# A change to a kernel

A Trainium2 kernel in raw Bass. Each change is traced through the code before it is run; then its result is given, and at the end why.

## The inputs

From the reference program:

~~~python
D_MODEL = 1024
BATCH = 1
SEQ = 1024
DEPTH = 1
HEAD_DIM = 64
N_HEADS = 8
N_KV_HEADS = 2
GQA_GROUP = N_HEADS // N_KV_HEADS
ATTN_WIDTH = N_HEADS * HEAD_DIM
KV_WIDTH = N_KV_HEADS * HEAD_DIM
POOL_WIDTH = D_MODEL // 2
POOL_WINDOWS = (2, 4, 8, 16)
N_POOL_GROUPS = len(POOL_WINDOWS)
POOL_GROUP_DIM = POOL_WIDTH // N_POOL_GROUPS
MAX_POOL_WINDOW = max(POOL_WINDOWS)
IN_WIDTH = ATTN_WIDTH + 2 * KV_WIDTH + POOL_WIDTH
MIX_WIDTH = ATTN_WIDTH + POOL_WIDTH
WINDOW = 128
BLOCK = 128
ROT_DIM = HEAD_DIM // 4
ROPE_THETA = 500000.0
D_FF = 4 * D_MODEL
N_MOD = 6
EPS = 1e-6
MAX_START = 1024
kernel_name = "hybrid_swa_sink_pool_adaln_block"
_drawn_inputs = setup_inputs
def setup_inputs(seed: int = 0) -> dict:
    key = jax.random.key(seed)
    ks = jax.random.split(key, 20)
    f32 = jnp.float32
    nrm = lambda k, shape, s: jax.random.normal(k, shape, f32) * s
    x = nrm(ks[0], (BATCH, SEQ, D_MODEL), 1.0)
    c = nrm(ks[1], (BATCH, D_MODEL), 1.0)
    start = jax.random.randint(ks[2], (BATCH, 1), 0, MAX_START, dtype=jnp.int32)
    positions = (start + jnp.arange(SEQ, dtype=jnp.int32)[None, :]).astype(jnp.int32)
    return {
        "x": x,
        "c": c,
        "positions": positions,
        "w_ada": nrm(ks[3], (DEPTH, D_MODEL, N_MOD * D_MODEL), 0.5 * D_MODEL ** -0.5),
        "b_ada": nrm(ks[4], (DEPTH, N_MOD * D_MODEL), 0.01),
        "norm1_g": 1.0 + nrm(ks[5], (DEPTH, D_MODEL), 0.05),
        "w_in": nrm(ks[6], (DEPTH, D_MODEL, IN_WIDTH), D_MODEL ** -0.5),
        "q_norm_g": 1.0 + nrm(ks[7], (DEPTH, HEAD_DIM), 0.05),
        "k_norm_g": 1.0 + nrm(ks[8], (DEPTH, HEAD_DIM), 0.05),
        "attn_sinks": nrm(ks[9], (DEPTH, N_HEADS), 0.5),
        "pool_w": nrm(ks[10], (DEPTH, N_POOL_GROUPS, POOL_GROUP_DIM, POOL_GROUP_DIM), POOL_GROUP_DIM ** -0.5),
        "pool_scale": 1.0 + nrm(ks[11], (DEPTH, POOL_WIDTH), 0.1),
        "w_o": nrm(ks[12], (DEPTH, MIX_WIDTH, D_MODEL), MIX_WIDTH ** -0.5),
        "norm2_g": 1.0 + nrm(ks[13], (DEPTH, D_MODEL), 0.05),
        "w_mlp_in": nrm(ks[14], (DEPTH, D_MODEL, D_FF), D_MODEL ** -0.5),
        "w_mlp_out": nrm(ks[15], (DEPTH, D_FF, D_MODEL), D_FF ** -0.5),
    }
def setup_inputs(seed=0):
    import zlib
    import numpy as np
    out = dict(_drawn_inputs(seed))
    spreads = {}
    factors = {'b_ada': 3.505,
     'norm1_g': 5.162,
     'q_norm_g': 8.0,
     'k_norm_g': 8.0,
     'attn_sinks': 200.0,
     'pool_scale': 2.726,
     'norm2_g': 7.256}
    for name, (base, spread) in spreads.items():
        noise = np.random.default_rng([zlib.crc32(name.encode()), seed]).standard_normal(out[name].shape)
        drawn = base * np.exp(spread * noise) if base else spread * noise
        out[name] = __import__('jax').numpy.asarray(drawn.astype(out[name].dtype))
    for name, factor in factors.items():
        out[name] = (out[name] * factor).astype(out[name].dtype)
    return out
~~~

## The kernel

This version passes the check below. Parts that the changes do not touch are left out, as marked.

~~~python
from contextlib import ExitStack
import concourse.bass as bass
import numpy as np
from concourse import mybir
P = 128
F32 = mybir.dt.float32
F32R = mybir.dt.float32r
BF16 = mybir.dt.bfloat16
I32 = mybir.dt.int32
ALU = mybir.AluOpType
ACT = mybir.ActivationFunctionType
AX_X = mybir.AxisListType.X
HEAD_DIM = 64
POOL_WINDOWS = (2, 4, 8, 16)
# ... lines 15 to 18 left out
MAX_WINDOW = max(POOL_WINDOWS)
# ... lines 20 to 33 left out
def build(nc, x, c, positions, w_ada, b_ada, norm1_g, w_in, q_norm_g, k_norm_g, attn_sinks,
# ... lines 35 to 39 left out
    PW = pool_scale.shape[1]
    AW = NH * HEAD_DIM
    KVW = (IN - AW - PW) // 2
    NKV = KVW // HEAD_DIM
    G = NH // NKV
    NP = pool_w.shape[1]
    NT = S // P
# ... lines 47 to 50 left out
    BAND = P + MAX_WINDOW
# ... lines 52 to 54 left out
    assert NT == 8 and KD == 8 and G == 4 and NKV == 2 and NP == 4 and D == 1024
# ... lines 56 to 62 left out
    with ExitStack() as ctx:
        def sem(name):
            return ctx.enter_context(nc.semaphore(name))
        def sb(name, shape, dt=F32):
            return ctx.enter_context(nc.sbuf_tensor(name, shape, dt))
        KB = 1024
        def over(name, shape, at, dt=F32):
            with ExitStack() as hold:
                if at:
                    hold.enter_context(nc.sbuf_tensor(name + "_below", [P, at // 4], F32))
                return hold.enter_context(nc.sbuf_tensor(name, shape, dt))
# ... lines 74 to 96 left out
        AT_SLOTS, AT_RAW, AT_ACC, AT_R, AT_H, AT_TOP = 0, 32 * KB, 48 * KB, 52 * KB, 132 * KB, 196 * KB
        slots = over("slots", [P, NT, D], AT_SLOTS)
        raw = over("raw", [P, RING, 1024], AT_RAW)
        acc = over("acc", [P, D], AT_ACC)
        with ExitStack() as mix_ctx:
            mix_ctx.enter_context(nc.sbuf_tensor("below_mix", [P, AT_R // 4], F32))
# ... lines 103 to 114 left out
            pr = mb("probs", [P, NKV, G, 2 * P])
            pTh = mb("pT_hi", [P, NKV, 2, G, P], F32R)
            pTl = mb("pT_lo", [P, NKV, 2, G, P], F32R)
            usb = mb("u_rows", [P, 2, PW])
            pooledT = mb("pooledT", [P, PW])
            poolw = mb("pool_w", [P, NP, P])
            band = mb("band", [P, NP, BAND])
            carry = mb("carry", [P, NP, MAX_WINDOW])
            mask = mb("mask", [P, 3 * P])
            gqk = mb("gqk", [P, 2, HEAD_DIM])
            trig = mb("trig", [P, NT, 4, HALF])
            rot = squares[:, AW + KVW:D].rearrange("p (j h a f) -> p j h a f", j=2, a=2, f=HALF)
            junk = pooledT[:, :].bitcast(BF16)
        junk_late = squares[:, 0:D // 2].bitcast(BF16)
        hT1 = over("hT_second", [P, 2, KD, P], AT_R + 123 * KB, F32R)
        woh = over("w_o_hi", [P, KD, D], AT_R, F32R)
        wol = over("w_o_lo", [P, KD, D], AT_R + 32 * KB, F32R)
        g1b = over("g1_rows", [P, D], AT_R + 64 * KB)
        mTh = over("mixT_hi", [P, KD, P], AT_R + 68 * KB, F32R)
        mTl = over("mixT_lo", [P, KD, P], AT_R + 72 * KB, F32R)
        hx = over("hx", [P, D], AT_R + 76 * KB)
        h2F = over("h2T_full", [P, NT, 2, KD, P], AT_H)
# ... lines 137 to 142 stand in the diff
        g2in = over("g2_pieces", [P, D], AT_TOP + 4 * KB)
        w1head = over("w1_head", [P, 2, 2, NK, P], AT_TOP, F32R)
        TF = over("t_sums", [P, 3, NK, HS], AT_SLOTS)
        TL = over("t_sums_lo", [P, 3, NK, HS], AT_SLOTS, F32R)
        TH = over("t_sums_hi", [P, 3, NK, HS], AT_R + 36 * KB, F32R)
        w1op = over("w1_operands", [P, 9, 2, NK, P], AT_R, F32R)
        w1sum = over("w1_sums", [P, 3, NK, P], AT_R + 68 * KB)
        actq_a = over("act_quads_a", [P, 4, HS], AT_R + 60 * KB)
        actq_b = over("act_quads_b", [P, 3, HS], AT_R + 74 * KB)
        upt = over("up_temps", [P, 4, HS], AT_SLOTS + 24 * KB)
        OPS2, RAWS2 = 7, 5
        op2_at = (AT_R, AT_R + 8 * KB, AT_R + 36 * KB, AT_R + 44 * KB, AT_R + 16 * KB, AT_R + 24 * KB, AT_R + 52 * KB)
        op2 = [over(f"down_operands{j}", [P, 2, 2, HS], at, F32R) for j, at in enumerate(op2_at)]
        raw2_at = (AT_RAW, AT_RAW + 8 * KB, AT_SLOTS, AT_SLOTS + 8 * KB, AT_SLOTS + 16 * KB)
        raw2 = [over(f"down_raw{j}", [P, 4, HS], at) for j, at in enumerate(raw2_at)]
        chain = over("w2_sums", [P, NBLK, HS], AT_H)
        yR = over("y_first", [P, 4, HS], AT_H + 32 * KB)
        yU = over("y_second", [P, 4, HS], AT_H + 40 * KB)
        xq = over("x2_quads", [P, 2, 4, HS], AT_H + 48 * KB)
        ytmp = over("y_temps", [P, 2, HS], AT_ACC)
        sb("all_places", [P, 204 * KB // 4])
        act_scr = nc.dram_tensor("act_scratch", [7, NBLK, P, HS], F32, kind="Internal").ap()
        x2_scr = nc.dram_tensor("x2_scratch", [NT, P, D], F32, kind="Internal").ap()
        psum = ctx.enter_context(nc.psum_tensor("psum", [P, 8, 512], F32))
        windows = psum[:, 1:3, 0:2 * BAND].rearrange("p b (g s) -> p b g s", s=BAND)
        def bank(j):
            return psum[:, j, :]
# ... lines 170 to 202 left out
        rows_turned = sem("rows_turned")
        cols_ready = sem("cols_ready")
        exp_c = sem("exp_c")
        angles_ready = sem("angles_ready")
        trig_ready = sem("trig_ready")
        consts_made = sem("consts_made")
        poolw_ready = sem("poolw_ready")
        posf_ready = sem("posf_ready")
        mask_ready = sem("mask_ready")
        mod_summed = sem("mod_summed")
        job_summed = sem("job_summed")
        g1_in = sem("g1_in")
        gate_hi, gate_lo = sem("gate_hi"), sem("gate_lo")
        mod_turned = sem("mod_turned")
        sc1_turned = sem("sc1_turned")
        mod_taken = sem("mod_taken")
        a1_ready = sem("a1_ready")
        wu_hi, wu_lo = sem("wu_hi"), sem("wu_lo")
        wqkv_hi, wqkv_lo = sem("wqkv_hi"), sem("wqkv_lo")
        wo_hi, wo_hi_pool = sem("wo_hi"), sem("wo_hi_pool")
        wo_lo_pool, wo_lo_dve = sem("wo_lo_pool"), sem("wo_lo_dve")
# ... lines 224 to 230 stand in the diff
        q_squared, kv_squared, qk_sums, qk_root = sem("q_squared"), sem("kv_squared"), sem("qk_sums"), sem("qk_root")
        q_gained, k_normed, qk_roped = sem("q_gained"), sem("k_normed"), sem("qk_roped")
        qk_turned, qk_hi, qk_lo = sem("qk_turned"), sem("qk_hi"), sem("qk_lo")
        v_hi, v_lo = sem("v_hi"), sem("v_lo")
        scored, max_ready, exped, den_ready, normed = (sem("scored"), sem("max_ready"), sem("exped"),
                                                       sem("den_ready"), sem("normed"))
        p_turned, pT_hi, pT_lo, pv_done, attn_kept = (sem("p_turned"), sem("pT_hi_ready"), sem("pT_lo_ready"),
                                                      sem("pv_done"), sem("attn_kept"))
        attn_added = sem("attn_added")
        mix_hi, mix_lo = sem("mix_hi"), sem("mix_lo")
        wo_used = sem("wo_used")
        x2_gated = sem("x2_gated")
        x2_ready, x2_squared, x2_root, x2_scaled = sem("x2_ready"), sem("x2_squared"), sem("x2_root"), sem("x2_scaled")
        x2_turned, h2_hi, h2_lo, h2_lo_last = sem("x2_turned"), sem("h2_hi"), sem("h2_lo"), sem("h2_lo_last")
        h2_half = [sem("h2_half0"), sem("h2_half1")]
        g2_in = sem("g2_in")
        act_relu, act_kept = sem("act_relu"), sem("act_kept")
        x2_kept = [sem("x2_kept0"), sem("x2_kept1"), sem("x2_kept2")]
        t_made, t4_made, t3_made, t_hi, t_lo = sem("t_made"), sem("t4_made"), sem("t3_made"), sem("t_hi"), sem("t_lo")
        head_hi, head_lo_pool, head_lo_dve = sem("head_hi"), sem("head_lo_pool"), sem("head_lo_dve")
        head_done, head_relu, head_kept, head_mixed = sem("head_done"), sem("head_relu"), sem("head_kept"), sem("head_mixed")
# ... lines 252 to 353 left out
        class Chain:
            def __init__(self, eng, s, base=0):
                self.eng, self.s, self.n, self.base = eng, s, 0, base
            def step(self, ins):
                ins.then_inc(self.s, 1)
                self.n += 1
            def wait(self):
                self.eng.wait_ge(self.s, self.base + self.n)
# ... lines 362 to 378 left out
        def freed(eng, n):
# ... lines 380 to 385 left out
            elif kind in adaln_jobs:
                eng.wait_ge(job_summed, KD * adaln_jobs.index(kind) + k + 1)
            elif kind == "x":
                eng.wait_ge(x2_ready, k + 1)
            elif kind == "wo":
# ... lines 391 to 422 left out
        def _(sp):
# ... lines 424 to 439 left out
            sp.dma_start(scale_row, pool_scale.to_broadcast([P, PW])).then_inc(params_in, 16)
# ... lines 441 to 488 left out
            def store_quad(b, quad):
                if quad == "A11":
                    sp.wait_ge(c11_kept, kept_count(b))
                elif quad in SQUARES:
# ... lines 493 to 525 left out
            for b in range(HEAD, NBLK):
                if b + 2 < NBLK:
                    load_w1(b + 2)
                elif b + 2 == NBLK:
# ... lines 530 to 576 left out
        def _(act):
# ... lines 578 to 603 left out
            def hi_h(t, h):
                if t >= 3:
                    act.wait_ge(kv_done, t)
                elif t == 2:
                    act.wait_ge(kv_done, 1)
                act.wait_ge(h_half[h], t + 1)
                nc.scalar.copy(hT(t)[0][:, 4 * h:4 * h + 4, :], xh[:, t % 2, 512 * h:512 * h + 512]
                               .rearrange("p (k n) -> p k n", n=P)).then_inc(h_hi, 1)
            def hi_wu(j):
                a = landed(act, ("wu", j))
                nc.scalar.copy(wih[:, 2 * j:2 * j + 2, QKV:IN], a.rearrange("p (k n) -> p k n", k=2)).then_inc(wu_hi, 1)
            def hi_wqkv(k):
                a = landed(act, ("wqkv", k))
                nc.scalar.copy(wih[:, k, 0:QKV], a[:, 0:QKV]).then_inc(wqkv_hi, 1)
# ... lines 618 to 633 left out
            def hi_pT(i, kv):
# ... lines 635 to 637 left out
                for blk in range(1 if i == 0 else 2):
                    nc.scalar.copy(pTh[:, kv, blk, :, :].rearrange("p h q -> p (h q)"), bank(4 + blk)).then_inc(pT_hi, 1)
            def keep_attn(i, kv):
                act.wait_ge(pv_done, 2 * i + kv + 1)
                o, d = attn_bank(i, kv), slice(HEAD_DIM * kv, HEAD_DIM * kv + HEAD_DIM)
                if 1 <= i and in_halves(i - 1):
                    act.wait_ge(attn_added, i)
                ins = nc.scalar.copy(slots[d, i, 0:AW], o[0:HEAD_DIM, :])
                if in_halves(i):
                    ins = nc.scalar.copy(slots[d, i + 1, 0:AW], o[HEAD_DIM:P, :])
# ... lines 648 to 663 left out
            def hi_qk(i):
# ... lines 665 to 667 left out
                for e in range(2):
                    r = slice(64 * e, 64 * e + 64)
                    nc.scalar.copy(qT[r, :, :].rearrange("p (m e) q -> p m e q", e=2)[:, :, e, :],
                                   bank(1)[r, :].rearrange("p (m q) -> p m q", q=P))
                nc.scalar.copy(kT[:, :, 0, i % 2, :],
                               psum[:, 2, 0:NKV * P].rearrange("p (g n) -> p g n", g=NKV)).then_inc(qk_hi, 1)
            def load_exp():
                nc.scalar.activation(small[:, 202:203], rx[:, 2:3], ACT.Exp, scale=0.0)
            def keep_pout(i):
                act.wait_ge(pout_done, i + 1)
                nc.scalar.copy(slots[:, i, D - PW:D], bank(7)).then_inc(pout_kept, 1)
            def hi_wo(k):
                a = landed(act, ("wo", k))
                nc.scalar.copy(woh[:, k, :], a).then_inc(wo_hi, 1)
            def hi_mix(i, h):
                if h == 0:
                    if in_halves(i):
                        act.wait_ge(attn_added, i + 1)
                    else:
                        act.wait_ge(attn_kept, 2 * i + 2)
                else:
                    act.wait_ge(pout_kept, i + 1)
                if i >= 1:
                    act.wait_ge(wo_used, 2 * (i - 1) + h + 1)
                nc.scalar.copy(mTh[:, 4 * h:4 * h + 4, :],
                               slots[:, i, 512 * h:512 * h + 512].rearrange("p (k n) -> p k n", n=P)).then_inc(mix_hi, 1)
            def keep_u(t):
# ... lines 695 to 701 stand in the diff
                    act.wait_ge(qk_sums, t)
                nc.scalar.activation(squares[:, 0:AW], bank(6), ACT.Square).then_inc(q_squared, 1)
            def square_kv(t):
                act.wait_ge(kv_done, t + 1)
                if t >= 1:
                    act.wait_ge(qk_sums, t)
                nc.scalar.activation(squares[:, AW:AW + KVW], psum[:, 3, 0:KVW], ACT.Square).then_inc(kv_squared, 1)
            def hi_v(t):
                if t >= 4:
                    act.wait_ge(pv_done, 2 * (t - 2))
                nc.scalar.copy(vv[:, t % 4, :, 0, :],
                               psum[:, 3, KVW:2 * KVW].rearrange("p (g d) -> p g d", g=NKV)).then_inc(v_hi, 1)
            def keep_pooled(t):
                act.wait_ge(band_done, t + 1)
                if t < 2:
                    act.wait_ge(x_squared, t + 3)
                nc.scalar.copy(pooledT[:, :].rearrange("p (b g s) -> p b g s", b=2, s=P),
                               windows[:, :, :, 0:P]).then_inc(pooled_kept, 1)
            def sines():
                act.wait_ge(angles_ready, 1)
                for j, at in ((1, 0), (2, 0), (0, ANG), (3, ANG)):
# ... lines 723 to 797 left out
            def hi_h2(i, h):
                act.wait_ge(h2_half[h], i + 1)
                nc.scalar.copy(h2T[:, i, 0, 4 * h:4 * h + 4, :], h2F[:, i, 1, 4 * h:4 * h + 4, :]).then_inc(h2_hi, 1)
# ... lines 801 to 807 left out
            def hi_head(b, quad):
# ... lines 809 to 811 left out
                nc.scalar.copy(head_op(b, quad)[:, 0, :, :], w1_quad(b, quad)).then_inc(head_hi, 1)
            def hi_t(x):
# ... lines 814 to 817 left out
                nc.scalar.copy(TH[:, x, :, :], TF[:, x, :, :]).then_inc(t_hi, 1)
            def hi_t3():
                act.wait_ge(t3_made, 1)
                nc.scalar.copy(h2T[:, NK:NT, 0, 0:NK, :], h2F[:, NK:NT, 1, 0:NK, :]).then_inc(t_hi, 1)
# ... lines 822 to 870 left out
            def hi_w1(b, name):
# ... lines 872 to 877 left out
                elif quad in ("A11", "A12"):
# ... lines 879 to 888 left out
                nc.scalar.copy(w1op[:, w1_slot(b, name), 0, :, :], w1_quad(b, quad)).then_inc(w1_hi, 1)
            def keep_first(b):
# ... lines 891 to 895 left out
                nc.scalar.copy(upt[:, 0, :], bank(4 * (b % 2))).then_inc(first_kept, 1)
# ... lines 897 to 908 left out
            def hi_gate_second():
                act.wait_ge(job_summed, 32)
                nc.scalar.copy(g2_hi[:, :], acc[:, :]).then_inc(gate_hi, 1)
# ... lines 912 to 918 left out
            def hi_step(n):
# ... lines 920 to 927 left out
                if step_name(n) == "P7":
                    nc.scalar.copy(o[:, 0, 0, :], r[:, 0, :])
                    nc.scalar.copy(o[:, 0, 1, :], chain[:, n % NBLK, :]).then_inc(op2_hi, 1)
                else:
                    nc.scalar.copy(o[:, 0, :, :], r[:, 0:2, :]).then_inc(op2_hi, 1)
# ... lines 933 to 971 left out
            for b in range(HEAD, NBLK):
                last = b + 1 == NBLK
                for n, name in enumerate(UP_NEXT):
# ... lines 975 to 991 left out
                    elif n not in (1, 6):
                        hi_step((0, 0, 1, 2, 3, 4)[n])
            square_quad(NBLK - 1, "A21")
            for n in range(5, STEPS):
                hi_step(n)
                if n == NBLK + 4:
                    for j in range(4):
                        act.wait_ge(tile_done, 4 * (NBLK - 1) + j + 1)
                        nc.scalar.copy(yR[:, j, :], bank(j)).then_inc(y_first, 1)
        @block.vector
        def _(dve):
# ... lines 1003 to 1007 left out
            own_d.wait()
            own_d.step(v.reciprocal(ctmp, ctmp))
            own_d.wait()
            own_d.step(v.tensor_tensor(silu, cin, ctmp, ALU.mult))
            own_d.wait()
# ... lines 1013 to 1019 left out
            def angles():
# ... lines 1021 to 1027 left out
                own_d.wait()
                own_d.step(v.tensor_scalar(a1_, a0, float(1 / (2 * np.pi)), ROUND_MAGIC, ALU.mult, ALU.add))
                own_d.wait()
                own_d.step(v.tensor_scalar(a2_, a1_, -ROUND_MAGIC, None, ALU.add))
                own_d.wait()
                for part in (TWO_PI_1, TWO_PI_2, TWO_PI_3):
                    own_d.step(v.scalar_tensor_tensor(out=a0, in0=a2_, scalar=-part, in1=a0, op0=ALU.mult, op1=ALU.add))
                    own_d.wait()
                own_d.step(v.tensor_scalar(a0, a0, PI_LIMIT, -PI_LIMIT, ALU.min, ALU.max))
                own_d.wait()
                own_d.step(v.tensor_scalar(a3, a0, -1.0, None, ALU.mult))
                own_d.wait()
                own_d.step(v.tensor_tensor(a3, a3, a0, ALU.max))
                own_d.wait()
                v.tensor_scalar(a1_, a3, -1.0, float(np.pi / 2), ALU.mult, ALU.add).then_inc(angles_ready, 1)
            for n in range(2 * KD):
# ... lines 1044 to 1047 left out
                elif n < 2 * KD - 1:
                    add_piece(acc_sc, ("sc1", n - KD), n - KD, mod_summed)
                else:
                    a = landed(dve, ("sc1", KD - 1))
                    for h in range(2):
                        cut = slice(512 * h, 512 * h + 512)
                        v.scalar_tensor_tensor(out=acc_sc[:, cut], in0=a[:, cut], scalar=silu[:, KD - 1:KD],
                                               in1=acc_sc[:, cut], op0=ALU.mult, op1=ALU.add).then_inc(mod_summed, 1)
# ... lines 1056 to 1067 left out
            def scale_1(h):
                c4 = slice(4 * h, 4 * h + 4)
# ... lines 1070 to 1074 left out
                own_d.wait()
# ... lines 1076 to 1122 left out
            def maxes(i, kv):
                dve.wait_ge(scored, 2 * i + kv + 1)
                w = P if i == 0 else 2 * P
                g = slice(kv * G, kv * G + G)
# ... lines 1127 to 1129 left out
                elif kv == 0:
# ... lines 1131 to 1136 left out
                own_d.wait()
                own_d.step(v.scalar_tensor_tensor(out=mr[:, g], in0=mx[:, g], scalar=-1.0, in1=rq(i)[:, g],
                                                  op0=ALU.mult, op1=ALU.mult))
                own_d.wait()
                own_d.step(v.tensor_tensor(negm[:, g], mr[:, g], nsink[:, g], ALU.min))
                own_d.wait()
                v.tensor_tensor(earg[:, g], sink[:, g], negm[:, g], ALU.add).then_inc(max_ready, 1)
            def dens(i, kv):
                g = slice(kv * G, kv * G + G)
                dve.wait_ge(exped, 2 * i + kv + 1)
                own_d.step(v.tensor_tensor(den[:, g], den[:, g], es[:, g], ALU.add))
                own_d.wait()
# ... lines 1149 to 1151 left out
            def lo_qk(i):
                dve.wait_ge(qk_hi, i + 1)
                for e in range(2):
                    r = slice(64 * e, 64 * e + 64)
                    hi, lo = (qT[rows_, :, :].rearrange("p (m e) q -> p m e q", e=2)[:, :, e, :]
                              for rows_ in (r, slice(64 - 64 * e, 128 - 64 * e)))
# ... lines 1158 to 1164 left out
            def lo_mix(i, h):
                dve.wait_ge(mix_hi, 2 * i + h + 1)
                v.tensor_tensor(mTl[:, 4 * h:4 * h + 4, :],
                                slots[:, i, 512 * h:512 * h + 512].rearrange("p (k n) -> p k n", n=P),
                                mTh[:, 4 * h:4 * h + 4, :].bitcast(F32), ALU.subtract).then_inc(mix_lo, 1)
            def add_carry(t):
                dve.wait_ge(pooled_kept, t + 1)
                c4 = carry[:, :, :].rearrange("p (b g) s -> p b g s", b=2)
                if t >= 1:
                    head = pooledT[:, :].rearrange("p (b g s) -> p b g s", b=2, s=P)[:, :, :, 0:MAX_WINDOW]
                    dve.wait_ge(carry_kept, t)
                    v.tensor_tensor(head, head, c4, ALU.add).then_inc(carry_added, 1)
                    dve.wait_ge(carry_added, t)
                v.tensor_copy(c4, windows[:, :, :, P:BAND]).then_inc(carry_kept, 1)
            def add_job_pieces(pieces):
                for n in pieces:
                    if n >= 1:
                        dve.wait_ge(job_summed, n)
                    if n in (8, 16):
                        dve.wait_ge(mod_turned, n // 8 + 1)
                    add_piece(acc[:, :], (adaln_jobs[n // 8], n % 8), n % 8, job_summed)
# ... lines 1186 to 1191 stand in the diff
                v.tensor_reduce(ssq, squares[:, 0:AW + KVW]
                                .rearrange("p (h d) -> p h d", d=HEAD_DIM), AX_X, ALU.add).then_inc(qk_sums, 1)
            def gain_q(t):
                dve.wait_ge(q_squared, t + 1)
                if t >= 1:
                    dve.wait_ge(qk_turned, t)
                v.tensor_tensor(qkn[:, 0:NH, :], bank(6).rearrange("p (h d) -> p h d", d=HEAD_DIM),
                                bcast(gqk[:, 0, :], 1, NH), ALU.mult).then_inc(q_gained, 1)
            def norm_k(t):
                dve.wait_ge(v_hi, t + 1)
                dve.wait_ge(qk_root, t + 1)
                for e in range(NKV):
                    ins = v.scalar_tensor_tensor(out=qkn[:, NH + 2 * e:NH + 2 * e + 2, :],
                                                 in0=bcast(psum[:, 3, HEAD_DIM * e:HEAD_DIM * (e + 1)], 1, 2),
                                                 scalar=rq(t)[:, NH + e:NH + e + 1], in1=bcast(gqk[:, 1, :], 1, 2),
                                                 op0=ALU.mult, op1=ALU.mult)
                ins.then_inc(k_normed, 1)
                v.tensor_tensor(vv[:, t % 4, :, 1, :],
                                psum[:, 3, KVW:2 * KVW].rearrange("p (g d) -> p g d", g=NKV),
                                vv[:, t % 4, :, 0, :].bitcast(F32), ALU.subtract).then_inc(v_lo, 1)
            def lo_gate_first():
                dve.wait_ge(gate_hi, 1)
                v.tensor_tensor(acc_lo[:, :], acc[:, :], g1_hi[:, :].bitcast(F32), ALU.subtract).then_inc(gate_lo, 1)
            dve.wait_ge(params_in, 16 * 5)
            own_d.step(v.tensor_scalar(nsink, sink, -1.0, None, ALU.mult))
            v.tensor_tensor(poolw[:, :, :].rearrange("p g d -> p (g d)"),
                            poolw[:, :, :].rearrange("p g d -> p (g d)"), scale_row, ALU.mult).then_inc(poolw_ready, 1)
            own_d.step(v.tensor_scalar(gqk[:, 0, :], gqk[:, 0, :], SCALE, None, ALU.mult))
            own_d.wait()
            gain_q(0)
            sum_qk(0)
            angles()
            norm_k(0)
            make_h(2, 0)
            make_h(2, 1)
# ... lines 1227 to 1232 stand in the diff
            lo_qk(0)
            norm_k(1)
            add_job_pieces(late_pieces[1])
            add_carry(1)
            for t in range(2, NT):
                maxes(t - 2, 0)
                if t in (3, 5):
                    dst, m = (b2, SH2) if t == 3 else (a2, SC2)
                    dve.wait_ge(mod_turned, t // 2 + 1)
                    v.tensor_reduce(dst, banks(1).rearrange("p (k n) -> p k n", n=P), AX_X, ALU.add).then_inc(mod_taken, 1)
                    dve.wait_ge(mod_taken, t // 2 + 1)
                    own_d.step(v.tensor_tensor(dst, dst, cols[:, 8 * m:8 * m + 8], ALU.add))
                    own_d.wait()
                    if t == 5:
                        own_d.step(v.scalar_tensor_tensor(out=a2, in0=a2, scalar=1.0, in1=cols[:, 56:64],
                                                          op0=ALU.add, op1=ALU.mult))
                        own_d.wait()
                add_job_pieces(first_pieces[t])
                if t == 2:
                    maxes(0, 1)
                    dens(0, 0)
                    make_h(3, 0)
                    make_h(3, 1)
                    dens(0, 1)
                    add_job_pieces(late_pieces[2])
                else:
                    dens(t - 2, 0)
                    add_job_pieces(between_pieces[t])
                    maxes(t - 2, 1)
                    add_job_pieces(late_pieces[t][:1])
                    lo_qk(t - 1)
                    dens(t - 2, 1)
                    add_job_pieces(late_pieces[t][1:])
                    if t == NT - 1:
# ... lines 1267 to 1272 stand in the diff
                    lo_pT(0, 1)
                gain_q(t)
                if 3 <= t and t + 1 < NT:
                    make_h(t + 1, 1)
                sum_qk(t)
                if t == NT - 1:
                    lo_wo(0)
                if t > 2:
                    lo_pT(t - 2, 1)
                if t + 1 < NT:
                    lo_h(t + 1, 0)
                add_carry(t)
                if t == NT - 1:
                    lo_mix(0, 0)
                if t == 2:
                    lo_h(3, 1)
                norm_k(t)
                if 3 <= t and t + 1 < NT:
                    lo_h(t + 1, 1)
                if t + 1 == NT:
                    lo_wo(1)
# ... lines 1294 to 1357 left out
            def sum_pair(j):
# ... lines 1359 to 1364 left out
                at = slice(j * P, (j + 1) * P)
                b12, b22 = h2F[:, NK + j, 1, 0:NK, :], h2F[:, NK + j, 1, NK:KD, :]
                own_d.step(v.tensor_tensor(TF[:, 0, :, at], b12, f32(h2T[:, j, 0, 0:NK, :]), ALU.subtract))
                own_d.wait()
# ... lines 1369 to 1373 left out
            def sum_fourth():
# ... lines 1375 to 1379 left out
                own_d.wait()
                v.tensor_tensor(t4, t4, f32(h2T[:, 0:NK, 1, NK:KD, :]), ALU.subtract).then_inc(t4_made, 1)
            def sum_third():
# ... lines 1383 to 1385 left out
                own_d.wait()
# ... lines 1387 to 1498 left out
            def sum_step(n):
# ... lines 1500 to 1506 left out
                if name == "P6":
                    dve.wait_ge(up_done, 7 * kept_count(NBLK - 1))
                    own_d.step(v.tensor_tensor(chain[:, f, :], r[:, 1, :], r[:, 2, :], ALU.subtract))
                    own_d.wait()
                    v.tensor_tensor(r[:, 1, :], chain[:, f, :], r[:, 3, :], ALU.add).then_inc(w2_summed, 1)
                elif name == "P5":
                    v.tensor_tensor(r[:, 1, :], r[:, 1, :], r[:, 2, :], ALU.subtract).then_inc(w2_summed, 1)
                else:
                    own_d.step(v.tensor_tensor(r[:, 1, :], r[:, 1, :], chain[:, f, :], ALU.add))
                    own_d.wait()
# ... lines 1517 to 1527 left out
            def gather(n, j):
# ... lines 1529 to 1534 left out
                elif name == "P2":
# ... lines 1536 to 1539 left out
                elif name == "P7":
                    v.tensor_tensor(yR[:, j, :], o, yR[:, j, :], ALU.add).then_inc(y_mixed, 1)
                elif name == "P5":
# ... lines 1543 to 1550 left out
                elif name == "P4":
# ... lines 1552 to 1577 left out
        def _(pool):
            own_p = Chain(pool, own["pool"])
            g = nc.gpsimd
            own_p.step(g.memset(ident[:, :], 0.0))
            own_p.wait()
            g.affine_select(out=ident[:, :], in_=ident[:, :], compare_op=ALU.not_equal, fill=1.0, base=0,
                            pattern=[[-1, P]], channel_multiplier=1).then_inc(ident_made, 1)
            own_p.step(g.memset(mhalf, -0.5))
            pool.wait_ge(ident_made, 2)
            own_p.step(g.memset(mask[:, 0:2 * P], 0.0))
            own_p.wait()
            own_p.step(g.affine_select(out=mask[:, 0:P], in_=mask[:, 0:P], compare_op=ALU.is_gt, fill=MASKED, base=0,
                                       pattern=[[1, P]], channel_multiplier=-1))
            own_p.step(g.affine_select(out=mask[:, P:2 * P], in_=mask[:, P:2 * P], compare_op=ALU.is_ge, fill=MASKED, base=0,
                                       pattern=[[-1, P]], channel_multiplier=1))
            own_p.wait()
            g.tensor_copy(mask[:, 2 * P:3 * P], mask[:, 0:P]).then_inc(mask_ready, 1)
            def band_of(i, cut, base):
                w, n = POOL_WINDOWS[i], cut.shape[1]
                own_p.step(g.affine_select(out=cut, in_=cut, compare_op=ALU.is_ge, fill=0.0, base=base,
                                           pattern=[[1, n]], channel_multiplier=-1))
                own_p.wait()
                own_p.step(g.affine_select(out=cut, in_=cut, compare_op=ALU.is_ge, fill=0.0, base=w - 1 - base,
                                           pattern=[[-1, n]], channel_multiplier=1))
                own_p.wait()
            def less_token(i, n):
                return g.tensor_tensor(band[:, i, 0:n], band[:, i, 0:n], ident[:, 0:n], ALU.subtract)
            def root(dst, src, n, done):
                own_p.step(g.tensor_scalar(dst, src, 1.0 / n, EPS, ALU.mult, ALU.add))
                own_p.wait()
                g.tensor_tensor(dst, dst, mhalf[:, 0:dst.shape[1]], ALU.pow).then_inc(done, 1)
            own_p.step(g.memset(band[:, :, P:BAND], 0.0))
            for i, w in enumerate(POOL_WINDOWS):
                own_p.step(g.memset(band[:, i, 0:P], 1.0 / w))
            own_p.wait()
            for i, w in enumerate(POOL_WINDOWS):
                if i == NP - 1:
                    pool.wait_ge(x_squared, 2)
                    root(rx[:, 0:2], ssx[:, 0:2], D, x_root)
                for s in range(w - 1):
                    own_p.step(g.memset(band[:, i, s:s + 1], float(np.float32(1.0) / np.float32(s + 1))))
                own_p.wait()
                band_of(i, band[:, i, 0:P], 0)
                own_p.step(less_token(i, P))
                own_p.wait()
                own_p.step(g.memset(band[:, i, P:BAND], 1.0 / w))
                own_p.wait()
                band_of(i, band[:, i, P:BAND], P)
            own_p.step(g.tensor_copy(small[:, 200:201], small[:, 164:165]))
            pool.wait_ge(own["pool"], own_p.n)
            g.tensor_copy(small[:, 201:202], small[:, 164:165]).then_inc(consts_made, 1)
            def normalise_last(i, kv):
                pool.wait_ge(den_ready, 2 * i + kv + 1)
                r = slice(kv * G, kv * G + G)
# ... lines 1632 to 1650 left out
            for t in range(NT):
                if t == 1:
                    root_x(3)
                elif 3 <= t and t + 1 < NT:
# ... lines 1655 to 1665 left out
                if t >= 1:
                    pool.wait_ge(k_normed, t)
                root(rq(t), ssq, HEAD_DIM, qk_root)
                if t == 0:
                    pool.wait_ge(params_in, 16 * 5)
                pool.wait_ge(k_normed, t + 1)
                if t == 0:
                    pool.wait_ge(trig_ready, 4)
                part = qkn[:, :, 0:ROT_DIM].rearrange("p h (a f) -> p h a f", a=2)
                for j in range(2):
                    own_p.step(g.tensor_tensor(rot[:, j, :, :, :], part, bcast(trig[:, t, 2 * j:2 * j + 2, :], 1, NHD),
                                               ALU.mult))
                own_p.wait()
                own_p.step(g.tensor_tensor(part[:, :, 0, :], rot[:, 0, :, 0, :], rot[:, 0, :, 1, :], ALU.subtract))
                g.tensor_tensor(part[:, :, 1, :], rot[:, 1, :, 0, :], rot[:, 1, :, 1, :], ALU.add).then_inc(qk_roped, 1)
                if t == 0:
                    pool.wait_ge(band_done, 1)
                    for i, w in enumerate(POOL_WINDOWS):
                        own_p.step(g.memset(band[:, i, 0:w], 1.0 / w))
                        own_p.wait()
                        band_of(i, band[:, i, 0:w], 0)
                        if i + 1 < NP:
                            own_p.step(less_token(i, w))
                            own_p.wait()
                    less_token(NP - 1, POOL_WINDOWS[-1]).then_inc(consts_made, 1)
            def root_x2(i):
                pool.wait_ge(x2_squared, i + 1)
                root(r2[:, i:i + 1], ss2[:, i:i + 1], D, x2_root)
            def lo_h2(i, h):
                pool.wait_ge(h2_hi, 2 * i + h + 1)
                if i >= NK:
                    pool.wait_ge(t_made, 2 * (i - NK) + 2)
                g.tensor_tensor(h2T[:, i, 1, 4 * h:4 * h + 4, :], h2F[:, i, 1, 4 * h:4 * h + 4, :],
                                h2T[:, i, 0, 4 * h:4 * h + 4, :].bitcast(F32), ALU.subtract).then_inc(h2_lo, 1)
            normalise_last(NT - 2, 0)
            wo_lo_made(pool, 5)
            lo_wo(6)
            normalise_last(NT - 2, 1)
            root_x2(0)
            normalise_last(NT - 1, 0)
            lo_h2(0, 0)
            normalise_last(NT - 1, 1)
            lo_h2(0, 1)
            root_x2(1)
            lo_h2(1, 0)
            root_x2(2)
            lo_h2(1, 1)
            def sum_w1(b):
                for j in range(2):
# ... lines 1715 to 1764 left out
        def _(pe):
            mm = nc.tensor.matmul
            def tr(o, i, rows_=P):
                return nc.tensor.transpose(o, i, ident[0:rows_, 0:rows_])
            def three(o, wh, wl, ah, al, first, last, adds=False):
                mm(o, wh, ah, start=first, stop=False, skip_group_check=adds)
                mm(o, wh, al, start=False, stop=False, skip_group_check=adds)
                return mm(o, wl, ah, start=False, stop=last, skip_group_check=adds)
# ... lines 1773 to 1777 left out
            def keep_clock(n, at):
                for _ in range(n):
                    mm(psum[:, at, 0:P], ident[:, :], ident[:, :], start=True, stop=True)
            def column_sum(o, sums, k):
                return mm(o, sums[:, k * P:(k + 1) * P], ones[:, 0:1].bitcast(F32), start=True, stop=True)
# ... lines 1783 to 1801 left out
            def attend(i, kv):
# ... lines 1803 to 1805 left out
                for blk in range(blocks):
# ... lines 1807 to 1809 left out
                    if in_halves(i):
                        v2 = vv[:, s, kv, :, :].rearrange("p h d -> p (h d)")
                        mm(o, v2, hi, start=blk == 0, stop=False)
                        pe.wait_ge(pT_lo, p_blocks(i, kv, blk))
                        ins = mm(o, v2, lo, start=False, stop=blk == blocks - 1)
                        continue
                    mm(o, vv[:, s, kv, 0, :], hi, start=blk == 0, stop=False)
                    mm(o, vv[:, s, kv, 1, :], hi, start=False, stop=False)
                    pe.wait_ge(pT_lo, p_blocks(i, kv, blk))
                    ins = mm(o, vv[:, s, kv, 0, :], lo, start=False, stop=blk == blocks - 1)
                ins.then_inc(pv_done, 1)
            def score(i, kv):
                if kv:
                    pe.wait_ge(max_ready, 2 * i + 1)
                elif i >= 1:
                    pe.wait_ge(pT_lo, p_blocks(i - 1, 1))
                else:
                    pe.wait_ge(h_half[1], 3)
                for h in range(G):
                    w = P if i == 0 else 2 * P
                    o = psum[:, 4 + h // 2, (h % 2) * 256:(h % 2) * 256 + w]
                    for a in range(2):
                        if i == 0:
                            k_ = kT[:, kv, a, 0, :]
                        else:
                            k_ = kT[:, kv, a, :, :].rearrange("p b n -> p (b n)")
# ... lines 1836 to 1843 stand in the diff
                for half in range(2):
                    ks = range(NK * half, NK * half + NK)
                    pe.wait_ge(h_hi, 2 * t + half + 1)
                    for k in ks:
                        mm(bank(0), h[:, k, :], wih[:, k, QKV:IN], start=k == 0, stop=False)
                        mm(bank(0), h[:, k, :], wil[:, k, QKV:IN], start=False, stop=False)
                    pe.wait_ge(h_lo, 2 * t + half + 1)
                    for k in ks:
                        ins = mm(bank(0), l[:, k, :], wih[:, k, QKV:IN], start=False, stop=k == KD - 1)
                ins.then_inc(u_done, 1)
            def pool_out(i):
                if i == 0:
                    pe.wait_ge(poolw_ready, 1)
                if i == 0:
                    pe.wait_ge(pooled_kept, 1)
                else:
                    pe.wait_ge(carry_added, i)
                    pe.wait_ge(pout_kept, i)
                if i >= 2:
                    pe.wait_ge(attn_kept, 2 * (i - 2) + 1)
                for j in range(NP):
                    ins = mm(psum[:, 7, j * P:(j + 1) * P], poolw[:, j, :], pooledT[:, j * P:(j + 1) * P],
                             start=True, stop=True)
                ins.then_inc(pout_done, 1)
            def turn_qk(i):
                pe.wait_ge(qk_roped, i + 1)
                pe.wait_ge(carry_kept, i + 1)
                for m in range(NH // 2):
                    tr(bank(1)[:, m * P:(m + 1) * P], qkn[:, 2 * m:2 * m + 2, :].rearrange("p h d -> p (h d)"))
                for e in range(NKV):
                    ins = tr(psum[:, 2, e * P:(e + 1) * P], qkn[:, NH + 2 * e:NH + 2 * e + 2, :].rearrange("p h d -> p (h d)"))
                ins.then_inc(qk_turned, 1)
            def pool_windows(t):
                pe.wait_ge(u_kept, t + 1)
                if t < 2:
                    pe.wait_ge(consts_made, t + 1)
                if t in (1, 2):
                    pe.wait_ge(qk_lo, t)
                elif t + 1 < NT:
                    pe.wait_ge(h_half[0], t + 2)
# ... lines 1884 to 1892 stand in the diff
            pe.wait_ge(posf_ready, 1)
            tr(psum[:, 4, 0:72], rows[0:72, :], 72).then_inc(rows_turned, 1)
            pe.wait_ge(mod_summed, KD)
            for k in range(KD):
                ins = column_sum(psum[:, k // 4, k % 4:k % 4 + 1], acc, k)
            ins.then_inc(mod_turned, 1)
            turn_x(0)
            pe.wait_ge(cols_ready, 1)
            turn_x(1)
            keep_clock(3, 2)
            for n, fill in ((13, 4), (14, 4), (15, 2)):
                pe.wait_ge(mod_summed, n)
                keep_clock(fill, 2)
            for h in range(2):
                pe.wait_ge(mod_summed, 2 * KD + h)
                for k in range(4):
                    ins = column_sum(psum[:, 2 + h, k:k + 1], acc_sc, 4 * h + k)
                ins.then_inc(sc1_turned, 1)
            pe.wait_ge(mod_taken, 1)
            keep_clock(4, 0)
            def hi_hi(o, k, a, b):
                return mm(o, hT(0)[0][:, k, :], wih[:, k, a:b], start=k == 0, stop=False)
            def lo_hi(o, k, a, b):
                return mm(o, hT(0)[1][:, k, :], wih[:, k, a:b], start=False, stop=False)
            def hi_lo(o, k, a, b):
                return mm(o, hT(0)[0][:, k, :], wil[:, k, a:b], start=False, stop=k == KD - 1)
            def project_u_first():
# ... lines 1920 to 1951 left out
                ins.then_inc(u_done, 1)
# ... lines 1953 to 1981 left out
            for t in range(2, NT):
# ... lines 1983 to 1988 left out
                else:
                    pe.wait_ge(carry_kept, 2)
                    turn_x(3)
                score(t - 2, 1)
                if t in (3, 5):
                    pe.wait_ge(mod_taken, t // 2 + 1)
                if t >= 3:
                    turn_qk(t - 1)
                pe.wait_ge(q_gained, t)
                project(bank(6), 0, AW, t).then_inc(q_done, 1)
                if t == 2:
                    for h in range(2):
                        pe.wait_ge(h_half[h], 4)
                    turn_qk(1)
                elif t + 1 < NT:
                    pe.wait_ge(qk_lo, t)
                    turn_x(t + 1)
                turn_p(t - 2, 0)
                pe.wait_ge(v_lo, t)
                project(psum[:, 3, 0:2 * KVW], AW, QKV, t).then_inc(kv_done, 1)
                turn_p(t - 2, 1)
# ... lines 2010 to 2016 stand in the diff
                pe.wait_ge(qk_lo, t)
                score(t - 1, 0)
                if t + 1 < NT:
                    pool_out(t)
            def project_out(i, k):
                pair = 1 if i % 2 else 6
                if k == 0:
                    if i >= 2:
                        pe.wait_ge(x2_gated, i - 1)
                    elif i == 1:
                        pe.wait_ge(mod_taken, 4)
                    else:
                        pe.wait_ge(q_gained, NT)
                        pe.wait_ge(pout_kept, NT)
                if i == 0:
                    wo_lo_made(pe, k)
                if k % 4 == 0:
                    pe.wait_ge(mix_lo, 2 * i + k // 4 + 1)
                for n in range(2):
                    ins = three(bank(pair + n), mTh[:, k, :], mTl[:, k, :], woh[:, k, 512 * n:512 * n + 512],
                                wol[:, k, 512 * n:512 * n + 512], k == 0, k == KD - 1)
# ... lines 2038 to 2042 left out
            def turn_x2(i, h):
# ... lines 2044 to 2047 left out
                elif h == 1:
                    pe.wait_ge(pT_lo, p_blocks(NT - 1, 1))
                    pe.wait_ge(h2_half[1], i)
                elif i >= 1:
# ... lines 2052 to 2060 left out
            def gate_rows(pair):
                pe.wait_ge(gate_lo, 1)
                for n in range(2):
                    mm(bank(pair + n), ones[:, :], g1_hi[:, 512 * n:512 * n + 512], start=True, stop=False)
                    ins = mm(bank(pair + n), ones[:, :], acc_lo[:, 512 * n:512 * n + 512], start=False, stop=True)
# ... lines 2066 to 2116 left out
            def up_product(b, name):
# ... lines 2118 to 2122 left out
                elif name == "P7":
                    pe.wait_ge(up_mixed, mix_count(b, "U2"))
                elif name == "P3":
                    pe.wait_ge(up_mixed, mix_count(b, "C22"))
                elif b < HEAD + 2:
                    pe.wait_ge(head_relu, max(n + 1 for n, out_ in enumerate(HEAD_OUT) if HEAD_BANK[out_] == o))
                elif name == "P1":
# ... lines 2130 to 2154 left out
            early, late = slice(0, NK), slice(NK, NT)
# ... lines 2156 to 2180 left out
            for b in range(HEAD, NBLK):
                for name in UP_NEXT:
                    up_product(b, name)
                    n = b - HEAD - KD - 2
                    if n in (0, 1) and name == "P6":
# ... lines 2186 to 2188 left out
                        mm(bank(at), ones[:, :], g2_hi[:, HS * n:HS * n + HS], start=True, stop=False)
                        mm(bank(at), ones[:, :], acc_lo[:, HS * n:HS * n + HS], start=False, stop=True).then_inc(mod_turned, 1)
            def down_tile(n, j):
# ... lines 2192 to 2196 left out
                if f == 0:
# ... lines 2198 to 2200 left out
                    elif name == "P6":
                        pe.wait_ge(up_mixed, mix_count(NBLK - 1, "S4"))
                        pe.wait_ge(c11_relu, kept_count(NBLK - 1))
                    elif name == "P2":
# ... lines 2205 to 2207 left out
                cut = slice(j * P, (j + 1) * P)
                three(bank(first + j), o[:, 0, 0, cut], o[:, 1, 0, cut], o[:, 0, 1, :], o[:, 1, 1, :],
# ... lines 2210 to 2238 left out
~~~

## The check

Each version is built for the chip and then run in the instruction-level simulator with its race detector on. The run must end, and the outputs must be finite and agree with the reference within bounds. A version can fail by a data race, a semaphore race, a deadlock, NaN or inf, wrong values, a read of memory that it has not written, or a refusal by the build. The simulator fills memory that was never written with NaN and refuses most reads of bytes that still belong to an earlier tile.

## Change 1, to the kernel above

~~~diff
--- before.py
+++ after.py
@@ -137,6 +137,9 @@
         h2T = over("h2T", [P, NT, 2, KD, P], AT_H, F32R)
         junk2 = hx[:, 0:D // 2].bitcast(BF16)
         g2b = over("g2_rows", [P, D], AT_TOP)
+        u_low = [over(f"u_low{j}", [P, PW], AT_SLOTS + (NT - 2 + j) * 4 * KB, F32R) for j in range(2)]
+        u_high = over("u_high", [P, 2, PW], AT_R + 139 * KB, F32R)
+        band_exact = over("band_exact", [P, NP, BAND], AT_R + 147 * KB, F32R)
         acc_lo = over("acc_lo", [P, D], AT_ACC, F32R)
         g1_hi = over("g1_hi", [P, D], AT_R + 80 * KB, F32R)
         g2_hi = over("g2_hi", [P, D], AT_TOP, F32R)
@@ -224,7 +227,7 @@
         x_squared, x_root, x_scaled = sem("x_squared"), sem("x_root"), sem("x_scaled")
         x_turned = sem("x_turned")
         h_half, h_hi, h_lo = [sem("h_half0"), sem("h_half1")], sem("h_hi"), sem("h_lo")
-        u_done, u_kept = sem("u_done"), sem("u_kept")
+        u_done, u_kept, u_lo = sem("u_done"), sem("u_kept"), sem("u_lo")
         band_done, pooled_kept, pout_done, pout_kept = sem("band_done"), sem("pooled_kept"), sem("pout_done"), sem("pout_kept")
         carry_added, carry_kept = sem("carry_added"), sem("carry_kept")
         q_done, kv_done = sem("q_done"), sem("kv_done")
@@ -695,7 +698,7 @@
                 act.wait_ge(u_done, t + 1)
                 if t >= 2:
                     act.wait_ge(band_done, t - 1)
-                nc.scalar.copy(usb[:, t % 2, :], bank(0)).then_inc(u_kept, 1)
+                nc.scalar.copy((usb if t == 0 else u_high)[:, t % 2, :], bank(0)).then_inc(u_kept, 1)
             def square_q(t):
                 act.wait_ge(q_done, t + 1)
                 if t >= 1:
@@ -1186,6 +1189,11 @@
             first_pieces = ([], [], (5,), (8,), (12, 13), (16,), (18, 19), (22,))
             between_pieces = ([], [], [], (9,), (14,), (17,), (20,), (23,))
             late_pieces = ((0, 1, 2, 3), (4,), (6, 7), (10, 11), (15,), [], (21,), [])
+            def lo_u(t):
+                dve.wait_ge(u_kept, t + 1)
+                if t >= 3:
+                    dve.wait_ge(band_done, t - 1)
+                v.tensor_tensor(u_low[t % 2][:, :], bank(0), u_high[:, t % 2, :].bitcast(F32), ALU.subtract).then_inc(u_lo, 1)
             def sum_qk(t):
                 dve.wait_ge(q_squared, t + 1)
                 dve.wait_ge(kv_squared, t + 1)
@@ -1227,6 +1235,7 @@
             add_carry(0)
             lo_h(2, 0)
             lo_h(2, 1)
+            lo_u(1)
             add_job_pieces(late_pieces[0])
             gain_q(1)
             sum_qk(1)
@@ -1267,6 +1276,7 @@
                         lo_gate_first()
                 if 3 <= t and t + 1 < NT:
                     make_h(t + 1, 0)
+                lo_u(t)
                 lo_pT(t - 2, 0)
                 if t == 2:
                     lo_qk(1)
@@ -1836,8 +1846,10 @@
                         ins = mm(o, qT[:, kv * G + h, :], k_, start=a == 0, stop=a == 1)
                 ins.then_inc(scored, 1)
             def project_u(t):
-                if t >= 1:
-                    pe.wait_ge(u_kept, t)
+                if t == 1:
+                    pe.wait_ge(u_kept, 1)
+                elif t >= 2:
+                    pe.wait_ge(u_lo, t - 1)
                 if t >= 3:
                     pe.wait_ge(attn_kept, 2 * (t - 2))
                 h, l = hT(t)
@@ -1884,9 +1896,16 @@
                     pe.wait_ge(h_half[1], t + 2)
                 else:
                     pe.wait_ge(qk_lo, t)
+                if t >= 1:
+                    pe.wait_ge(u_lo, t)
                 for j in range(NP):
-                    ins = mm(windows[:, j // 2, j % 2, :], usb[:, t % 2, j * P:(j + 1) * P], band[:, j, :],
-                             start=True, stop=True)
+                    cut = slice(j * P, (j + 1) * P)
+                    if t == 0:
+                        ins = mm(windows[:, j // 2, j % 2, :], usb[:, 0, cut], band[:, j, :], start=True, stop=True)
+                    else:
+                        exact = band_exact[:, j, :]
+                        mm(windows[:, j // 2, j % 2, :], u_high[:, t % 2, cut], exact, start=True, stop=False)
+                        ins = mm(windows[:, j // 2, j % 2, :], u_low[t % 2][:, cut], exact, start=False, stop=True)
                 ins.then_inc(band_done, 1)
             pe.wait_ge(ident_made, 2)
             pe.wait_ge(rows_in, 16 * 4)
@@ -2010,7 +2029,7 @@
                 pe.wait_ge(pout_kept, t)
                 attend(t - 2, 0)
                 pool_windows(t)
-                pe.wait_ge(u_kept, t + 1)
+                pe.wait_ge(u_lo, t)
                 attend(t - 2, 1)
                 if t == NT - 1:
                     pool_out(t)
~~~

### Trace

1. The hunks, in order.
   - Declarations: `u_low[0..1]` (F32R, 2 KiB each) over slots 6 and 7, `u_high` (4 KiB) at AT_R + 139 KB, `band_exact` at AT_R + 147 KB.
   - Semaphore `u_lo`.
   - `keep_u`: t = 0 writes `usb`, later trips write `u_high`.
   - `lo_u(t)`: new DVE subtract from bank 0.
   - Two call sites: `lo_u(1)` before the loop, `lo_u(t)` in every loop trip.
   - `project_u`: waits `u_kept` 1 at t = 1, then `u_lo` t-1.
   - `pool_windows`: wait on `u_lo` t, and for t >= 1 two F32R matmuls in place of one F32.
   - PE loop: `u_kept` t+1 becomes `u_lo` t before `attend(t - 2, 1)`.

2. Who writes `band_exact`? No line writes that name. The sizes of the `mb` list tell what lies below it: `pr`, `pTh` and `pTl` are 8 KiB each, `usb` 4 KiB, `pooledT` 2 KiB, `poolw` 2 KiB, `band` 4*144*4 = 2304 bytes. If `usb` starts at 139 KB, then 139 + 4 + 2 + 2 = 147 KB is exactly the start of `band`. Counting back, `pTh` would start at 123 KB, which is where `hT_second` is laid. Counting forward from AT_R: `wih` and `wil` as [P, 8, 1280] take 80 KiB, and the other buffers implied by their uses (`xh`, first `hT`, `qkn`, `qT`, `kT`, `vv`, `squares`) come to 8+8+3+4+4+4+4 = 35 KiB, so `pr` starts at 115 KB. Their declarations are left out, but both counts agree. `u_high` is therefore `usb`, and `band_exact` is `band`, element for element; Pool's writes to `band` fill it.

3. Are the values right in F32R? Trip 0 uses fractions such as 1/3 and keeps the F32 path. After `band_done` 1 Pool rewrites columns 0:w with 1/w, less one on the diagonal. The contents are then 0, 1/2..1/16 and -1/2, -3/4, -7/8, -15/16, all of a few significant bits. The data is split into a rounded part and its remainder, as elsewhere in this kernel. The order of rewrite and read is closed by `pe.wait_ge(consts_made, t + 1)`, which is 2 at t = 1.

4. Are the operands legal? `lo_u` has one PSUM input (bank 0), one SBUF input and an SBUF output; the Trainium skill allows VectorE at most one tensor input from PSUM. The matmul takes both operands as F32R, with 144 output columns inside one bank. The group runs start then stop, back to back, before the next j starts in that bank, so a later start cannot clear a group still accumulating. The Trainium skill does not say whether a builder check asks for F32R bytes to be produced under that dtype; `u_high` and `u_low` are, and `band_exact` has no writer of its own name. This remains a risk with no deciding line.

5. Reuse of `u_high`. t = 1: slot 1, first write. t = 2: slot 0, `act.wait_ge(band_done, t - 1)` gives 1, so trip 0's matmul is finished with it. t = 3: slot 1, `band_done` 2; `pool_windows(1)` itself waited `u_lo` 1, so DVE's read of that slot is over too. t = 7: `band_done` 6, which implies `u_lo` 5. Both readers are closed through one wait.

6. Reuse of `u_low`. t = 1 and 2 are first writes. At t = 3, `dve.wait_ge(band_done, t - 1)` is 2, which is `pool_windows(1)`, the last reader of buffer 1. At t = 7 it is 6, which is `pool_windows(5)`. The PE reads wait `u_lo` t, reached only by `lo_u(t)`: there are seven increments on DVE in order, values 1..7.

7. Bank 0. ACT reads it in `keep_u`, DVE reads it only after `u_kept` t+1, so the two reads do not collide. PE overwrites: `project_u(2)` waits `u_lo` 1 and `project_u(7)` waits `u_lo` 6. `project_u(1)` waits `u_kept` 1, which suffices as no `lo_u(0)` exists. The removed wait `u_kept` t+1 before `attend(t - 2, 1)` is replaced by `u_lo` t, and `lo_u(t)` itself waited `u_kept` t+1, so nothing is lost. The use of bank 0 between `project_u(1)` and the loop is left out.

8. Do the `u_low` bytes collide with other users of `slots`? `keep_pout` writes columns 512:1024, while `u_low` covers 0:512. `keep_attn(i, kv)` writes slot i, and i+1 when halved. Slot 6 is first touched by `keep_attn(6, 0)`, after `pv_done` 13, from the attention of tile 6 after trip 7's loop body; PE ran `pool_windows(6)` earlier, and the skill has matmuls complete in program order. Slot 7 is first touched by tile 7, attended after trip 7's loop body, hence after `pool_windows(7)`. The attention side is closed.

9. Could slots 6 and 7 hold anything earlier? The loads of `x` and the place where it is scaled before `turn_x` are left out. If `slots` holds tiles 6 and 7 until their late transposes, `lo_u(1)` would overwrite tile 7. No printed line loads into `slots` or reads `x` from it, so this stays open and is the largest doubt.

10. Deadlock, before the loop: `lo_u(1)` needs `u_done` 2, hence `h_lo` 4, from `lo_h(1, ·)`, whose place on DVE is left out; the printed calls before `lo_u(1)` are already `lo_h(2, ·)`. `pool_windows(1)` waits `qk_lo` 1, made by `lo_qk(0)` later on DVE, and `lo_u(1)` does not need it.

11. Deadlock, trip 4: `lo_u(4)` needs `u_kept` 5 and `band_done` 3. `project_u(4)` needs `h_lo` 10, from `lo_h(4, ·)` in trip 3, and `attn_kept` 4, from attention of tile 1 in trip 3. Neither depends on later DVE work of trip 4. `pool_windows(4)` then needs `u_lo` 4 and `h_half[1]` 6; `make_h(5, 1)` follows `lo_u(4)` and needs nothing from `pool_windows(4)`. Trip 7 has `lo_u(7)` before `lo_pT(5, 0)`, with `band_done` 6 already due from trip 5's windows. The exact places of `project_u` on PE and `keep_u` on ACT are left out; no printed line forms a cycle.

12. The u path stays clean downstream: `add_carry` and `keep_pooled` still read `windows` after `band_done`, raised by the last of the eight matmuls in a trip.

13. Weighing. Every printed write, read and wait of the new buffers is ordered, and the F32R band is exact. The riskiest new access is the `u_low` write into slots 6 and 7; on the attention side it is closed by `act.wait_ge(pv_done, 2 * i + kv + 1)`, while earlier users are unseen. Next is the F32R read of `band_exact` under a name nothing writes, whose bytes and order are closed by `consts_made`. The forecast is a pass, with real doubt over those two; if it fails, a race or wrong values over `slots`, or a build refusal of the F32R operand, would be the likeliest form.

Verdict before the run: it passes the check (chance of passing: 57 in 100).

### Result

The version read memory that it had not written, or went out of bounds.

~~~text
RuntimeError: Attempt to read data for sbuf tensor band_exact (id: 64) accessed memory that's potentially conflicting with
  - band (line 104, 
~~~

## Trying a fix

The message, cut after "line 104,", refuses a read of `band_exact` because its bytes still belong to `band`. The change's line `exact = band_exact[:, j, :]` makes `pool_windows(1)` read that name, but every printed write of those bytes before that read (`memset`, `band_of`, `less_token`) goes through `band`. Step 2 of the trace took equal addresses for a filled operand; ownership goes by tensor. `u_high` over `usb` has no such slip: `keep_u` writes it before each read, as `lo_u` does `u_low`. The repair has to write all of `band_exact` after trip 0's F32 read and after the last change to `band`. Pool's tail of `t == 0` is that place: it has waited `band_done` 1, and `consts_made` 2 already holds PE back. `lo_h2` likewise reads `h2F` and writes `h2T` in place.

~~~diff
--- before.py
+++ after.py
@@ -1698,5 +1698,7 @@
                             own_p.step(less_token(i, w))
                             own_p.wait()
-                    less_token(NP - 1, POOL_WINDOWS[-1]).then_inc(consts_made, 1)
+                    own_p.step(less_token(NP - 1, POOL_WINDOWS[-1]))
+                    own_p.wait()
+                    g.tensor_copy(band_exact[:, :, :], band[:, :, :]).then_inc(consts_made, 1)
             def root_x2(i):
                 pool.wait_ge(x2_squared, i + 1)
~~~

The copy gives every byte of `band_exact` a writer under its own name and in F32R; the entries keep their values. `consts_made` still ends at 2, and the extra step is counted by the same chain. The copy needs `band` to start exactly at AT_R + 147 KB, which is likely from the sizes. A second fault may show: if left-out lines keep late tiles of x in `slots`, `u_low` overwrites them. That doubt weighs about as much as the cure. Chance of passing: 57 in 100.

The patched version passed the check.

The run confirms that a writer under the name `band_exact` lets the check pass; it was not run on a chip. If the two starts coincide, which the forecast calls likely from sizes, the copy rewrites the same values: the check falls quiet and the computation is unchanged. It gives up no part of the change. The guess about x in `slots` brought no failure.

## Why change 1 failed

The rule is the check's own: bytes belong to the tile that wrote them last, whatever other name shares the address. Before the change `pool_windows` read `band`, the name Pool wrote, so ownership held. `pe.wait_ge(consts_made, t + 1)` ordered the read before and after the change. A chip has no tile ownership, so likely only the checker objects; this was not run, and the start of `band` is not printed.

The trace in hindsight. Step 2 asked the right question, answered "No line writes that name", and then closed it with "Pool's writes to `band` fill it", an argument about addresses where the check's stated rule goes by tile. Step 4 noticed that "`band_exact` has no writer of its own name" but treated it as a build matter about dtype. Step 13 said the bytes were "closed by `consts_made`"; a semaphore orders the read and does not move ownership.

The doubt over slots 6 and 7 in step 9 did not come about: the patched version keeps `u_low` there and passes.

Step 5's "`band_done` 6, which implies `u_lo` 5" holds: `pool_windows(5)` raises `band_done` to 6 only after its own wait for `u_lo` 5.

To carry over. When a change lays a second tensor name over bytes filled through another name, look for a write under the new name before its first read; the same address and a semaphore wait do not satisfy this simulator's ownership check.
